# Hybrid block: adaptive norm, chunked linear recurrence, causal latent attention, gated projection

A Trainium2 kernel in Tile, and a series of changes to it. Each change is traced through the code, then its result is given.

The kernel normalises and modulates `x`, splits it into high and low float32r parts in `hTh` and `hTl`, and projects it with three matmuls per block, storing `r`, `k`, `v` and the gates in DRAM. Eight units of the recurrence then run, with `tmat`, `chain` and `post` as generators: `products`, `invert` and `tmat` prepare the triangular solve, `chain` carries the state through four trips of two chunks each, and `post` normalises and gates the result. Attention follows as a software pipeline of scores, softmax, transposes and `mix`, running `AHEAD` steps apart. The output projection accumulates each half of the columns in PSUM, adds the residual and applies the final norm. Tiles of one tag share `bufs` slots, and semaphores generated from the recorded reads and writes order the engines.

## The inputs

The reference program's inputs, by name, type and shape:

~~~text
x: float32 [1, 1024, 1024]
c: float32 [1, 1024]
positions: int32 [1, 1024]
norm_g: float32 [1, 1024]
w_ada: float32 [1, 1024, 3072]
b_ada: float32 [1, 3072]
w_in: float32 [1, 1024, 3360]
w_vmix_down: float32 [0, 1024, 32]
mu_shift: float32 [1, 1664]
mu_vmix: float32 [0, 32]
w0: float32 [1, 512]
w_decay_up: float32 [1, 64, 512]
a0: float32 [1, 512]
w_iclr_up: float32 [1, 64, 512]
v0: float32 [0, 512]
w_vmix_up: float32 [0, 32, 512]
k_k: float32 [1, 512]
k_a: float32 [1, 512]
r_k: float32 [1, 8, 64]
lnx_w: float32 [1, 512]
lnx_b: float32 [1, 512]
q_norm_g: float32 [1, 384]
kv_norm_g: float32 [1, 256]
w_uq: float32 [1, 384, 768]
w_ukv: float32 [1, 256, 1024]
w_out: float32 [1, 1024, 1024]
final_g: float32 [1024]
~~~

## The kernel

This version passes the check below. Parts that the changes do not touch are left out, as marked.

~~~python
import math
from contextlib import ExitStack, contextmanager
import numpy as np
import concourse.bass as bass
import concourse.tile as tile
from concourse import mybir
from concourse._compat import with_exitstack
F32 = mybir.dt.float32
F32R = mybir.dt.float32r
BF16 = mybir.dt.bfloat16
I32 = mybir.dt.int32
AF = mybir.ActivationFunctionType
ALU = mybir.AluOpType
AX = mybir.AxisListType
PSUM = bass.MemoryType.PSUM
DRAM = bass.MemoryType.DRAM
P = 128
S = 1024
D = 1024
NK = D // P
HALF = 512
H = 8
NP = 4
RW = 512
C = 64
NC_ = S // C
O_LORA = 1536
O_GR = 1664
O_CQ = 2176
O_CKV = 2560
O_KR = 2816
O_GM = 2848
EPS = 1e-6
GN_EPS = 64e-5
KAPPA = math.exp(-0.5)
QUICK = (20, 100)
BKR = 4
BV = 2
CB = {"GA": 10, "rq": 3, "KB": 2, "ST": 2, "N": 1}
AHEAD = 2
PTB = 3
ORDER = tuple((s, i) for s in range(2) for i in range(8))
EARLY = 58
AHS = (58, 59)
QKS = (1, 2, 3, 4, 5, 6, 8, 9, 10, 11, 12)
WRAW = 2
PREP = ((0, 0, 1, 2, 3, 15, 15), (4, 4, 5, 6, 7, 13, 13), (9, 9, 10, 11, 12, 14, 14), (0, 0, 1, 2, 3, 5, 5))
PROD = ((17, 19), (15, 18), (17, 21), (9, 13))
BONUS = (12, 1, 1)
TURN = ((2, 13, 14), (2, 5, 6), (2, 5, 6))
FETCH = (11, 8, 11, 1)
TMAT = ((16, 18), (15, 17), (15, 17), (13, 15))
POST = ((1, 1, 5, 5, 8), (0, 0, 9, 9, 13))
EVAC = 120
QT_ = 256
STEPS = (20, 20, 24, 24, 24, 24, 24, 24, 24, 24, 14)
RATE = (2.3, 2.2, 1.69, 1.69, 1.69, 1.69, 1.69, 1.69, 1.69, 1.69, 1)
SCALE = 96 ** -0.5
_COLS = [("c", 8), ("norm_g", 8), ("b_shift", 8), ("b_scale", 8), ("mu", 13), ("a0", 4), ("k_k", 4),
         ("k_a", 4), ("r_k", 4), ("lnx_w", 8), ("lnx_b", 8), ("q_g", 3), ("kv_g", 2),
         ("inv", 1), ("sgn", 1), ("hs_a", 1), ("hs_b", 1), ("ones", 1), ("pw", 1)]
_COL = {}
for _n, _k in _COLS:
    _COL[_n] = sum(k for _, k in _COLS[: len(_COL)])
NCOL = sum(k for _, k in _COLS)
_CST = [("ident", 128), ("blk", 128), ("cum", 128), ("m_a", 128), ("m_b", 128), ("caus", 128)]
_CS = {}
for _n, _k in _CST:
    _CS[_n] = (sum(k for _, k in _CST[: len(_CS)]), _k)
NCST = sum(k for _, k in _CST)
@with_exitstack
def hymba_kernel(ctx: ExitStack, tc: tile.TileContext, x, pos, cols, cst, winit, w_ada, b_gate, w_in, w_lora, w0,
                 w_uqn, w_uqr, w_k, w_v, w_out, final_g, out, dbg=None):
    nc = tc.nc
    V, A, G, T, SY = nc.vector, nc.scalar, nc.gpsimd, nc.tensor, nc.sync
    def tap(name, ap):
        if dbg is not None and name in dbg:
            SY.dma_start(dbg[name], ap)
    def pool(stack, name, bufs=1, **kw):
        if kw.get("space") is not DRAM:
            kw["reuse_waits"] = "tile"
        return stack.enter_context(tc.tile_pool(name=name, bufs=bufs, **kw))
    const = pool(ctx, "const")
    dram = pool(ctx, "dram", space=DRAM)
    colt = const.tile([P, NCOL], F32, name="colt")
    SY.dma_start(colt[:], cols)
    cstt = const.tile([P, NCST], F32, name="cstt")
    def col(name, i=0):
        return colt[:, _COL[name] + i: _COL[name] + i + 1]
    def cs(name):
        a, n = _CS[name]
        return cstt[:, a: a + n]
    ident = cs("ident")
    identb = const.tile([P, P], BF16, name="identb")
    causb = const.tile([P, P], BF16, name="causb")
    rs = [const.tile([P, 8], F32, name=f"rs{i}") for i in range(2)]
    d_cos = dram.tile([P, S], F32, name="d_cos")
    d_sin = dram.tile([P, S], F32, name="d_sin")
    d_gate = dram.tile([1, D], F32, name="d_gate")
    d_bv = [dram.tile([P, S], F32, name=f"d_bv{p}") for p in range(NP)]
    d_rkv = {(n, p): dram.tile([P, S], F32, name=f"d_{n}{p}") for n in "rkv" for p in range(NP)}
    d_y = [dram.tile([P, S], F32, name=f"d_y{p}") for p in range(NP)]
    d_gr = [dram.tile([P, S], F32, name=f"d_gr{p}") for p in range(NP)]
    d_gm = [dram.tile([P, S], F32, name=f"d_gm{p}") for p in range(NP)]
    d_c = [dram.tile([P, S], F32, name=f"d_c{p}") for p in range(5)]
    d_kr = dram.tile([2, 32, S], F32, name="d_kr")
    d_n = [dram.tile([32, 32, 32], F32, name=f"d_n{i}") for i in range(8)]
    d_w = [dram.tile([32, 32, 32], F32, name=f"d_w{i}") for i in range(8)]
    d_qr = dram.tile([2, H, 32, S], F32, name="d_qr")
# ... lines 110 to 114 left out
    hTh = [hpool.tile([P, S], F32R, name=f"hTh{k}") for k in range(NK)]
    hTl = [hpool.tile([P, S], F32R, name=f"hTl{k}") for k in range(NK)]
    w_in_r = w_in.rearrange("(k p) n -> p k n", p=P)
    def load_w(c0, m, dst=wpool, nb=4, src=wpool, nr=WRAW):
        parts = []
        for q in range(2):
            ks = slice(q * 4, q * 4 + 4)
            raw = src.tile([P, 4, P], F32, tag="wraw", name="wraw", bufs=nr)
            hi = dst.tile([P, 4, P], F32R, tag="whi", name="whi", bufs=nb - 1)
            lo = dst.tile([P, 4, P], F32R, tag="wlo", name="wlo", bufs=nb - 1)
            SY.dma_start(raw[:, :, :m], w_in_r[:, ks, c0:c0 + m])
            A.copy(hi[:, :, :m], raw[:, :, :m])
            G.tensor_tensor(lo[:, :, :m], raw[:, :, :m], hi[:, :, :m].bitcast(F32), ALU.subtract)
            parts.append((hi, lo))
        return parts
    def mm3(ps, m, w, hsl, k, first, last):
        hi, lo = w[k // 4]
        a, b = hTh[k][:, hsl], hTl[k][:, hsl]
        T.matmul(ps[:m], lhsT=hi[:, k % 4, :m], rhs=a, start=first, stop=False)
        T.matmul(ps[:m], lhsT=hi[:, k % 4, :m], rhs=b, start=False, stop=False)
        T.matmul(ps[:m], lhsT=lo[:, k % 4, :m], rhs=a, start=False, stop=last)
# ... lines 136 to 143 left out
    LW = lwp.tile([P, S], F32, name="LW")
    hpi = lwp.tile([P, 1], F32, name="hpi")
    V.memset(hpi[:], math.pi / 2)
    a0h = lwp.tile([P, 4], F32, name="a0h")
    V.tensor_scalar(a0h[:], colt[:, _COL["a0"]:_COL["a0"] + 4], 0.5, None, ALU.mult)
    kah = lwp.tile([P, 4], F32, name="kah")
    V.tensor_scalar(kah[:], colt[:, _COL["k_a"]:_COL["k_a"] + 4], 0.5, None, ALU.mult)
    kam = lwp.tile([P, 4], F32, name="kam")
    V.tensor_scalar(kam[:], kah[:], -1.0, 1.0, ALU.mult, ALU.add)
    omu = lwp.tile([P, 13], F32, name="omu")
# ... lines 154 to 158 left out
    def etile(nm):
        return evp.tile([P, HALF], F32, tag="e2", name=nm, bufs=3)
    def first(f):
        def g(*a):
            with tc.high_priority(offset=EVAC):
                f(*a)
        return g
    def evac_shift(ti, dest):
        carry = []
        @first
        def f(h, ps):
# ... lines 170 to 172 left out
            if h == 0:
                cy = evp.tile([P, 1], F32, tag="cy", name="cy", bufs=4)
# ... lines 175 to 185 left out
        return f
    def evac_gate(dst):
        @first
        def f(h, ps):
            tg = etile("tg")
            A.activation(tg[:], ps[:], AF.Tanh, scale=0.5)
            V.scalar_tensor_tensor(tg[:], tg[:], 1.0, ps[:], ALU.add, ALU.mult)
            SY.dma_start(dst[:, h * HALF:(h + 1) * HALF], tg[:])
        return f
    cc = colt[:, _COL["c"]:_COL["c"] + 8]
    csil = const.tile([P, 8], F32, name="csil")
# ... lines 197 to 200 left out
    GROUP = [(O_LORA, evac_shift(12, None)), (RW, evac_shift(4, ("k", 0))), (RW + P, evac_shift(5, ("k", 1)))]
    with ExitStack() as s0:
        st = pool(s0, "st0")
        xt = [ch.tile([P, D], F32, tag=t, name=f"xt{i}", bufs=CB[t])
              for i, t in enumerate(("rq", "rq", "rq", "KB", "KB", "ST", "ST", "N"))]
        bs1 = st.tile([P, 8], F32, name="bs1")
        V.tensor_scalar(bs1[:], colt[:, _COL["b_scale"]:_COL["b_scale"] + 8], 1.0, None, ALU.add)
        def load_ada(kt):
            parts = []
            for q in range(4):
                t = ch.tile([P, 2, 2, P], F32, tag="GA", name="wa", bufs=CB["GA"])
                for g in range(2):
                    SY.dma_start(t[:, :, g, :], w_ada_r[:, 2 * q:2 * q + 2, g * D + kt * P:g * D + (kt + 1) * P])
                parts += [t[:, 0], t[:, 1]]
            return parts
        def load_x(i):
            SY.dma_start(xt[i][:], x[i * P:(i + 1) * P, :])
            ss = st.tile([P, 1], F32, tag="ss", name="ss", bufs=8)
            A.activation(hTl[i][:], xt[i][:], AF.Square, accum_out=ss[:])
            V.tensor_scalar(ss[:], ss[:], 1.0 / D, EPS, ALU.mult, ALU.add)
            G.tensor_tensor(ss[:], ss[:], col("pw"), ALU.pow)
            V.tensor_scalar(xt[i][:], xt[i][:], ss[:], None, ALU.mult)
        def modulation(kt):
            w = wa.pop(kt)
            ma = st.tile([P, 2, P], F32, tag="ma", name="ma", bufs=2)
# ... lines 226 to 228 left out
            mp = psA.tile([P, 2], F32, tag="rp", name="mp")
            for g in range(2):
                T.matmul(mp[:, g:g + 1], lhsT=ma[:, g, :], rhs=col("ones"), start=True, stop=True)
            sc = st.tile([P, 2], F32, tag="sc", name="sc", bufs=3)
# ... lines 233 to 235 left out
        def turn_x(kt, h):
            hs = slice(h * HALF, (h + 1) * HALF)
            sc = scs[kt]
            tp = psA.tile([P, HALF], F32, tag="rp", name="tp")
            for j in range(4):
                T.transpose(tp[:, j * P:(j + 1) * P], xt[h * 4 + j][:, kt * P:(kt + 1) * P], ident)
            hf = st.tile([P, HALF], F32, tag="hf", name="hf", bufs=2)
            A.activation(hf[:], tp[:], AF.Identity, scale=sc[:, 1:2], bias=sc[:, 0:1])
            A.copy(hTh[kt][:, hs], hf[:])
            V.tensor_tensor(hTl[kt][:, hs], hf[:], hTh[kt][:, hs].bitcast(F32), ALU.subtract)
# ... lines 246 to 260 left out
        acc = [[(psM if m == 0 else psA).tile([P, HALF], F32, tag=t, name=f"acc{m}{h}", bufs=1 if m == 1 else 2)
# ... lines 262 to 281 left out
    def proj(c0, m, evac):
        def steps(w):
            for h in range(2):
                ps = psM.tile([P, HALF], F32, tag="mm", name="mm")
                for k in range(NK):
                    mm3(ps, m, w, slice(h * HALF, (h + 1) * HALF), k, k == 0, k == NK - 1)
                    if k == NK - 1:
                        evac(h, ps)
                    yield
        return lambda: load_w(c0, m), steps
    def shift_tile(p, nm):
        ti = {"r": 0, "k": 4, "v": 8}[nm] + p
        return proj(ti * P, P, evac_shift(ti, (nm, p)))
    def latent(which, c0, n, base):
        def ev(i):
            def f(h, ps):
# ... lines 298 to 302 left out
                sp = psM.tile([P, 4], F32, tag="mm", name="lps")
# ... lines 304 to 315 left out
    def scale_ckv():
        for h in range(2):
# ... lines 318 to 324 left out
            ps = psM.tile([P, HALF], F32, tag="mm", name="rps")
# ... lines 326 to 357 left out
    def rotate(x, n, hs, dst, tile=None, tabs=None):
        swap = [(i + 16) % 32 for i in range(32)]
        tile = tile or (lambda nm, dt=F32: evp.tile([P, HALF], dt, tag="e2", name=nm, bufs=3))
# ... lines 361 to 377 left out
    def krope():
        def ev(h, ps):
            hs = slice(h * HALF, (h + 1) * HALF)
            kr = etile("kraw")
            A.copy(kr[0:32], ps[0:32])
            rotate(kr, 32, hs, [d_kr[j, :, hs] for j in range(2)])
        return proj(O_KR, 32, ev)
    tm = pool(left, "tm")
    kbp = pool(top, "kbp", side="right")
    TTs = [ch.tile([P, 8, C], F32, name=f"TT{i}") for i in range(2)]
# ... lines 388 to 390 left out
    def t2(nm, shape=(P, 8, C)):
        return tm.tile(list(shape), F32, tag="t2", name=nm, bufs=5)
    def flat(t):
        return t[:].rearrange("p c t -> p (c t)")
    def pairs(un):
        return [(a, 2 * un["g"] + a, slice(a * QT_, (a + 1) * QT_)) for a in range(2)]
    def load_rkv(un, nm):
        t = (vp if nm == "v" else rkvp).tile([P, 2 * QT_], F32, tag="v" if nm == "v" else "kr", name=nm,
                                             bufs=BV if nm == "v" else BKR)
        for a, p, aq in pairs(un):
            assert (nm, p, un["t"] // 2) in stored, (nm, p, un)
            SY.dma_start(t[:, aq], d_rkv[nm, p][:, un["ts"]])
        return t
    def prep(un):
        cp = slice(un["g"] * 2 * P, (un["g"] + 1) * 2 * P)
        k = load_rkv(un, "k")
        wl = tm.tile([P, 2, P], F32, tag="wl", name="wl")
        SY.dma_start(wl[:].rearrange("p a n -> p (a n)"), w_lora[:, cp])
        w0b = tm.tile([P, 2, P], F32, tag="w0b", name="w0b")
# ... lines 410 to 414 left out
        ps = psA.tile([P, 4, P], F32, tag="rp", name="zps")
        aps = psA.tile([P, HALF], F32, tag="rp", name="aps")
# ... lines 417 to 431 left out
        ps = psA.tile([P, HALF], F32, tag="rp", name="nps")
# ... lines 433 to 435 left out
        rn = tm.tile([P, 8], F32, tag="rn", name="rn", bufs=2)
# ... lines 437 to 445 left out
        ps = psA.tile([P, 8, C], F32, tag="rp", name="cps")
        for i in range(4):
            T.matmul(flat(ps)[:, i * P:(i + 1) * P], lhsT=z[:, i, :], rhs=cs("cum"), start=True, stop=True)
        E = tm.tile([P, 8, C + 1], F32, tag="E", name="E")
# ... lines 450 to 453 left out
        eL = ch.tile([P, 8], F32, tag="eL", name="eL", bufs=4)
# ... lines 455 to 457 left out
        ps = psA.tile([P, HALF], F32, tag="rp", name="kps")
# ... lines 459 to 463 left out
        kb = kbp.tile([P, 8, 2, C], F32, tag="kb", name="kb", bufs=2)
        rq = ch.tile([P, 8, 2, C], F32, tag="rq", name="rq", bufs=CB["rq"])
# ... lines 466 to 469 left out
        un["kwr"] = kwr = tm.tile([P, HALF], F32, tag="kwr", name="kwr")
# ... lines 471 to 479 left out
    def bonus(un):
        ps = psA.tile([P, HALF], F32, tag="rp", name="bps")
        T.matmul(ps[:], lhsT=cs("blk"), rhs=un["kwr"][:], start=True, stop=True)
        v = un["v"] = load_rkv(un, "v")
        bv = t2("bv0", (P, HALF))
        V.tensor_tensor(bv[:], ps[:], v[:], ALU.mult)
        for a, p, aq in pairs(un):
            SY.dma_start(d_bv[p][:, un["ts"]], bv[:, aq])
    def products(un, q):
        kb, rq = un["kb"], un["rq"]
        pp = [psA.tile([P, 4, P], F32, tag="rp", name="gps") for _ in range(2)]
# ... lines 491 to 497 left out
        for s in range(2):
            mk = cs("m_b" if s else "m_a")
            ga = ch.tile([P, 4, P], F32, tag="GA", name="GA", bufs=CB["GA"])
# ... lines 501 to 505 left out
    def alloc_b(un):
        un["KB"] = ch.tile([P, 2, 8, C], F32, tag="KB", name="KB", bufs=CB["KB"])
        un["ST"] = ch.tile([P, 8, 2, C], F32, tag="ST", name="ST", bufs=CB["ST"])
    def turn_kb(un):
        ps = [psA.tile([P, 8, C], F32, tag="rt", name="tps") for _ in range(2)]
        for c in range(8):
            for s in range(2):
                rows = slice(s * 64, s * 64 + 64)
                T.transpose(ps[s][:, c, :], un["kb"][rows, c, :, :].rearrange("p a t -> p (a t)"), ident[rows, rows])
        for s in range(2):
            A.activation(un["KB"][:, s], ps[s][:], AF.Copy, scale=col("hs_b" if s else "hs_a"))
    def turn_v(un, q):
        qs = slice(q * 4, q * 4 + 4)
        ps = psA.tile([64, 4, P], F32, tag="rt", name="vps")
        for i in range(4):
            c = q * 4 + i
            T.transpose(ps[:, i, :], un["v"][:, c * C:(c + 1) * C], ident)
        A.copy(un["ST"][64:128, qs, 0, :], ps[:, :, 0:64])
        A.copy(un["ST"][0:64, qs, 1, :], ps[:, :, 64:128])
    def invert(un):
        i = un["n"]
        N = ch.tile([P, 32, 32], F32, tag="N", name="N", bufs=CB["N"])
        for q in range(4):
            SY.dma_start(N[q * 32:(q + 1) * 32], d_n[i][:])
        W = ch.tile([P, 8, 32], F32, tag="W", name="W")
        SY.dma_start(W[:].rearrange("p i t -> p (i t)"), winit)
        tp = ch.tile([P, 128], F32, tag="wtmp", name="wtmp")
        for u in range(31):
            n, m = u // 4 + 1, 31 - u
            t = tp[:, :n * m].rearrange("p (i t) -> p i t", i=n)
            V.tensor_tensor(t, W[:, 0:n, u:u + 1].to_broadcast([P, n, m]),
                            N[:, u:u + 1, u + 1:32].to_broadcast([P, n, m]), ALU.mult)
            V.tensor_tensor(W[:, 0:n, u + 1:32], W[:, 0:n, u + 1:32], t, ALU.subtract)
        d = d_w[i][:].rearrange("n (i q) t -> q n i t", q=4)
        for q in range(4):
            SY.dma_start(d[q], W[q * 32:(q + 1) * 32])
    def fetch(un):
        i = un["n"]
        TT = un["TT"] = TTs[i % 2]
        dw = d_w[i][:].rearrange("(s c b) i j -> s b i c j", s=2, b=2)
        W1 = ch.tile([P, 8, 32], F32, tag="W1", name="W1")
        T1 = un["T1"] = ch.tile([P, 8, 32], F32, tag="T1", name="T1")
        for s in range(2):
            a = s * 64
            SY.dma_start(W1[a:a + 32], dw[s, 0])
            SY.dma_start(TT[a + 32:a + 64, :, 32:64], dw[s, 1])
            SY.dma_start(TT[a:a + 32, :, 0:32], dw[s, 0])
            V.transpose(flat(T1)[a:a + 32], flat(W1)[a:a + 32])
    def tmat(un):
        GA, TT, T1 = un["GA"], un["TT"], un["T1"]
        ps = psA.tile([P, 8, 32], F32, tag="rt", name="y1ps")
        for c in range(8):
            for s in range(2):
                a = s * 64
                T.matmul(ps[a + 32:a + 64, c, :], lhsT=GA[s][c // 4][a:a + 32, c % 4, 32:64], rhs=T1[a:a + 32, c, :],
                         start=True, stop=True)
        Y1 = ch.tile([P, 8, 32], F32, tag="Y1", name="Y1")
        A.mul(Y1[32:64], ps[32:64], -1.0)
        V.tensor_scalar(Y1[96:128], ps[96:128], -1.0, None, ALU.mult)
        yield
        ps = psA.tile([P, 8, 32], F32, tag="rt", name="y2ps")
        for c in range(8):
            for s in range(2):
                a = s * 64
                T.matmul(ps[a:a + 32, c, :], lhsT=Y1[a + 32:a + 64, c, :], rhs=TT[a + 32:a + 64, c, 32:64],
                         start=True, stop=True)
        A.copy(TT[0:32, :, 32:64], ps[0:32])
        V.tensor_copy(TT[64:96, :, 32:64], ps[64:96])
        for q in range(2):
            A.copy(GA[0][q][0:64, :, 0:C], un["rq"][0:64, q * 4:q * 4 + 4, 0, :])
            A.copy(GA[1][q][64:128, :, 0:C], un["rq"][64:128, q * 4:q * 4 + 4, 0, :])
        yield
    @contextmanager
    def quick(un):
        with tc.high_priority(offset=QUICK[un["n"] > 5]):
            yield
    def chain(un, nxt):
        ST, GA, TT, KB, rq, eL = (un[n] for n in ("ST", "GA", "TT", "KB", "rq", "eL"))
        lo, hi = slice(0, 64), slice(64, 128)
        rows = (lo, hi)
        Sv = un.get("S")
        if Sv is None:
            G.memset(ST[0:64, 0:8:4, 0, :], 0.0)
            G.memset(ST[64:128, 0:8:4, 1, :], 0.0)
        ps = psA.tile([P, 3, 2, C], F32, tag="rc", name="rc", bufs=1)
        Y = un["Y"] = psA.tile([P, 8, C], F32, tag="ry", name="Y", bufs=1)
        for i in range(4):
            last = i == 3 and nxt is None
            cc = [a * 4 + i for a in range(2)]
            for a in range(2):
                for s in range(2):
                    T.matmul(ps[rows[s], 0, a, :], lhsT=GA[s][a][:, i, 0:C], rhs=ST[:, cc[a], s, :], start=True, stop=True)
            X = ch.tile([P, 2, C], F32, tag="X", name="X", bufs=2)
            with quick(un):
                A.copy(X[:], ps[:, 0])
            yield
            for a in range(2):
                for s in range(2):
                    T.matmul(ps[rows[s], 1, a, :], lhsT=TT[rows[s], cc[a], :], rhs=X[rows[s], a, :], start=True, stop=True)
            with quick(un):
                A.mul(ST[lo, i:8:4, 0, :], ps[lo, 1], -1.0)
                A.mul(ST[hi, i:8:4, 1, :], ps[hi, 1], -1.0)
            yield
            Sn = None if last else ch.tile([P, 2, C], F32, tag="S", name="S", bufs=2)
            for a in range(0 if last else 2):
                for s in range(2 if Sv else 0):
                    T.matmul(ps[rows[s], 2, a, :], lhsT=ident[rows[s], rows[s]], rhs=Sv[rows[s], a, :],
                             start=True, stop=False)
                for s in range(2):
                    T.matmul(ps[rows[s], 2, a, :], lhsT=KB[:, s, cc[a], :], rhs=ST[:, cc[a], s, :],
                             start=Sv is None, stop=True)
            if not last:
                dst, n = (ST, i + 1) if i < 3 else (nxt["ST"], 0)
                with quick(un):
                    for a in range(2):
                        for s in range(2):
                            A.mul(dst[rows[s], a * 4 + n, s, :], ps[rows[s], 2, a, :], eL[rows[s], cc[a]:cc[a] + 1])
                    for a in range(2):
                        A.mul(Sn[:, a], ps[:, 2, a], eL[:, cc[a]:cc[a] + 1])
            for a in range(2):
                for s in range(2 if Sv else 0):
                    T.matmul(Y[rows[s], cc[a], :], lhsT=rq[rows[s], cc[a], 1, :], rhs=Sv[rows[s], a, :],
                             start=True, stop=False)
                for s in range(2):
                    T.matmul(Y[rows[s], cc[a], :], lhsT=GA[s][a][:, i, C:2 * C], rhs=ST[:, cc[a], s, :],
                             start=Sv is None, stop=True)
            Sv = Sn
            if i == 3 and nxt:
                nxt["S"] = Sv
            yield
    def post(un):
        Y = un["Y"]
        ys = evp.tile([P, 8, C], F32, tag="p2", name="ys", bufs=2)
        A.copy(ys[:], Y[:])
        last = un["n"] == 7
        def fetched(nm, src):
            t = etile(nm) if last else evp.tile([P, HALF], F32, tag="p2", name=nm, bufs=2)
            for a, p, aq in pairs(un):
                SY.dma_start(t[:, aq], src[p][:, un["ts"]])
            return t
        early = [fetched("bv", d_bv), fetched("gr", d_gr)] if last else None
        s1 = evp.tile([P, 8], F32, tag="s1", name="s1")
        V.tensor_reduce(s1[:], ys[:], AX.X, ALU.add)
        V.tensor_scalar(s1[:], s1[:], 1.0 / C, None, ALU.mult)
        G.tensor_tensor(ys[:], ys[:], s1[:, :, None].to_broadcast([P, 8, C]), ALU.subtract)
        yield
        y2 = evp.tile([P, 8, C], F32, tag="p2", name="y2", bufs=2)
        A.activation(y2[:], ys[:], AF.Square)
        s2 = evp.tile([P, 8], F32, tag="s2", name="s2")
        V.tensor_reduce(s2[:], y2[:], AX.X, ALU.add)
        V.tensor_scalar(s2[:], s2[:], 1.0 / C, GN_EPS, ALU.mult, ALU.add)
        G.tensor_tensor(s2[:], s2[:], col("pw").to_broadcast([P, 8]), ALU.pow)
        G.tensor_tensor(ys[:], ys[:], s2[:, :, None].to_broadcast([P, 8, C]), ALU.mult)
        yield
        for q in range(2):
            p = 2 * un["g"] + q
            ps = (psM if last else psA).tile([64, 4, P], F32, tag="mm" if last else "rt", name="ytps")
            for i in range(4):
                T.transpose(ps[:, i, :], ys[:, q * 4 + i, :], ident)
            for s in range(2):
                rows = slice(s * 64, s * 64 + 64)
                A.activation(y2[rows, q * 4:q * 4 + 4, :], ps[:, :, rows], AF.Identity,
                             scale=col("lnx_w", 2 * p + s)[0:64], bias=col("lnx_b", 2 * p + s)[0:64])
            yield
        bv = early[0] if last else fetched("bv", d_bv)
        y2f = y2[:].rearrange("p c t -> p (c t)")
        G.tensor_tensor(y2f, bv[:], y2f, ALU.add)
        gr = early[1] if last else fetched("gr", d_gr)
        V.tensor_tensor(gr[:], y2f, gr[:], ALU.mult)
        for a, p, aq in pairs(un):
            SY.dma_start(d_y[p][:, un["ts"]], gr[:, aq])
        yield
    def gate_r(p):
        return proj(O_GR + p * P, P, evac_gate(d_gr[p]))
    def gate_m(p):
        return proj(O_GM + p * P, P, evac_gate(d_gm[p]))
    st2, st2b = ctx.enter_context(ExitStack()), ExitStack()
    lat = {}
    def split_to(hi, lo, src, hi_eng="act", lo_eng="dve"):
        if hi_eng == "act":
            A.copy(hi, src)
        else:
            G.tensor_scalar(hi, src, 1.0, 1.0, ALU.mult, ALU.mult)
        (V if lo_eng == "dve" else G).tensor_tensor(lo, src, hi.bitcast(F32), ALU.subtract)
    def load_c(n, base, nm):
        cpool[nm] = pool(st2, nm)
        chi, clo = [[cpool[nm].tile([P, S], F32R, tag="c", name=f"{nm}{w}{i}", bufs=2 * n) for i in range(n)] for w in "hl"]
        for h in range(2):
            hs = slice(h * HALF, (h + 1) * HALF)
            for i in range(n):
                t = etile("cr")
                SY.dma_start(t[:], d_c[base + i][:, hs])
                split_to(chi[i][:, hs], clo[i][:, hs], t[:])
        return chi, clo
    def load_up(w, g, n, c0, m, tag, raws, his, bufs=1):
        hi = his.tile([P, n, m], F32R, tag=tag + "h", name=tag + "h", bufs=bufs)
        lo = his.tile([P, n, m], F32R, tag=tag + "l", name=tag + "l", bufs=bufs)
        raw_ = []
        for k in range(n):
            raw_.append(raws(tag + "r")[:, :m])
            SY.dma_start(raw_[k], w[k * P:(k + 1) * P, c0:c0 + m])
        for k in range(n):
            raw = raw_[k]
            G.tensor_scalar(raw, raw, col(g, k), 1.0, ALU.mult, ALU.mult)
            split_to(hi[:, k], lo[:, k], raw)
        return hi, lo
    def up(ps, n, w, c0, m, ct, hs):
        hi, lo = w
        chi, clo = ct
        for k in range(n):
            T.matmul(ps, lhsT=hi[:, k, c0:c0 + m], rhs=chi[k][:, hs], start=k == 0, stop=False)
            T.matmul(ps, lhsT=hi[:, k, c0:c0 + m], rhs=clo[k][:, hs], start=False, stop=False)
            T.matmul(ps, lhsT=lo[:, k, c0:c0 + m], rhs=chi[k][:, hs], start=False, stop=k == n - 1)
            if k < n - 1:
                yield
    def load_qk(hp, raws=etile):
        return (load_up(w_k, "kv_g", 2, hp * P, P, "wk", raws, b1), load_up(w_uqn, "q_g", 3, hp * P, P, "wq", raws, b1))
    def heads_qk(hp, w, bank):
        wk, wq = w
        for n, w, ct, dst in ((2, wk, lat["ckv"], KT), (3, wq, lat["cq"], QT)):
            for h in range(2):
# ... lines 727 to 729 left out
                for s in range(2):
                    rows = slice(s * 64, s * 64 + 64)
                    t = dst[hp % 2]
                    evacs[:] = [A.copy(t[0:64, s, 0, hs], ps[rows]),
                                V.tensor_tensor(t[0:64, s, 1, hs], ps[rows], t[0:64, s, 0, hs].bitcast(F32), ALU.subtract)]
                yield
        for s in range(2):
            G.dma_start(QT[hp % 2][64:96, s], d_qr[:, 2 * hp + s].rearrange("j r t -> r j t"))
    KT, QT, evacs = [], [], []
    def qk_tiles(pool, b):
        KT.append(pool.tile([96, 2, 2, S], F32R, name=f"kt{b}"))
        QT.append(pool.tile([96, 2, 2, S], F32R, name=f"qt{b}"))
        for s in range(2):
            G.dma_start(KT[b][64:96, s], d_kr[:].rearrange("j r t -> r j t"))
    def latents():
        nonlocal b1
        left.close()
        b1 = pool(st2, "b1")
        lat["cq"] = load_c(3, 0, "cq")
        lat["wr"] = [load_up(w_uqr, "q_g", 3, 0, P, "wq", etile, b1)]
        yield
        top.close()
        lat["ckv"] = load_c(2, 3, "ckv")
        yield
    def values():
        nonlocal Vt
        right.close()
        Vt = pool(st2, "vt").tile([P, 8, NP, 2, 2, C], F32R, name="Vt")
        ckv = lat["ckv"]
        with ExitStack() as s2:
            b2 = pool(s2, "b2v")
            def raws(nm):
                return b2.tile([P, HALF], F32, tag="raw", name=nm, bufs=4)
            def qrope(i, h):
                hs = slice(h * HALF, (h + 1) * HALF)
                ps = psM.tile([P, HALF], F32, tag="mm", name="qrps")
                yield from up(ps[:], 3, lat["wr"][i], 0, P, lat["cq"], hs)
                q1 = b2.tile([P, HALF], F32, tag="q1", name="q1", bufs=2)
                A.copy(q1[:], ps[:])
                rotate(q1, P, hs, [d_qr[j, 4 * i:4 * i + 4, :, hs].rearrange("h r t -> (h r) t") for j in range(2)],
                       lambda nm, dt=F32: b2.tile([P, HALF], dt, tag=nm, name=nm, bufs=2), tabs)
                yield
# ... lines 772 to 774 left out
            for d in (d_cos, d_sin):
                tabs.append(b2.tile([P, S], F32, name="tabs", tag="tabs", bufs=2))
                SY.dma_start(tabs[-1][:], d[:])
            yield from qrope(0, 0)
            for i in range(8):
                ps = psM.tile([P, HALF], F32, tag="mm", name="vps")
                ts_ = slice(i * P, (i + 1) * P)
                for k in range(2):
                    T.matmul(ps[:], lhsT=ckv[0][k][:, ts_], rhs=wv[0][:, k, :], start=k == 0, stop=False)
                    T.matmul(ps[:], lhsT=ckv[0][k][:, ts_], rhs=wv[1][:, k, :], start=False, stop=False)
                    T.matmul(ps[:], lhsT=ckv[1][k][:, ts_], rhs=wv[0][:, k, :], start=False, stop=k == 1)
                    if k == 0:
                        yield
# ... lines 788 to 796 left out
        yield from heads_qk(0, w, lambda: psM.tile([P, HALF], F32, tag="mm", name="qkps"))
    cpool, Vt, b1 = {}, None, None
    units = [dict(n=i, g=i // 4, t=i % 4, ts=slice(i % 4 * QT_, (i % 4 + 1) * QT_)) for i in range(8)]
    def gate_row():
        for q in range(4):
            qs = slice(q * 256, (q + 1) * 256)
            gs = wpool.tile([1, 256], F32, tag="gs", name="gs")
            SY.dma_start(gs[:], b_gate[:, qs])
            ag = wpool.tile([P, 256], F32, tag="ag", name="ag")
            for e in range(8):
                wg = wpool.tile([P, 256], F32, tag="wg", name="wg", bufs=2)
# ... lines 808 to 815 left out
            gp = psM.tile([1, 256], F32, tag="mm", name="gp")
# ... lines 817 to 842 left out
    def late(n):
        return min(n, 2) + (n == 7)
    def after(n):
        at_ = {}
        def put(j, f):
            at_.setdefault(j, []).append(f)
# ... lines 849 to 913 left out
    rss = b1.tile([P, 8], F32, name="rss")
    V.tensor_scalar(rss[:], rs[0][:], SCALE, None, ALU.mult)
    rsn = b1.tile([P, 8], F32, name="rsn")
    V.tensor_scalar(rsn[:], rs[0][:], -SCALE, None, ALU.mult)
    PTs, probs, tail, ocs, od = {}, {}, [], {}, {}
    def scores(hp, s, i):
# ... lines 920 to 923 left out
        sp = psB.tile([P, S], F32, tag="s", name="sp", bufs=2)
# ... lines 925 to 933 left out
    def softmax_a(i, sp):
        n = (i + 1) * P
        mx = at.tile([P, 1], F32, tag="mx", name="mx", bufs=4)
        V.reduce_max(mx[:], sp[:, 0:n], axis=AX.X)
        V.tensor_scalar(mx[:], mx[:], rsn[:, i:i + 1], None, ALU.mult)
        return mx
    def softmax_b(i, sp, mx):
        n = (i + 1) * P
        pr = at.tile([P, S], F32, tag="pr", name="pr", bufs=3)
        sm = at.tile([P, 1], F32, tag="sm", name="sm", bufs=4)
        A.activation(pr[:, 0:n], sp[:, 0:n], AF.Exp, scale=rss[:, i:i + 1], bias=mx[:], accum_out=sm[:])
        V.reciprocal(sm[:], sm[:])
        for a in range(0, n, HALF):
            e = min(n, a + HALF)
            G.tensor_scalar(pr[:, a:e], pr[:, a:e], sm[:], 1.0, ALU.mult, ALU.mult)
        return pr
    def turn_pe(hp, s, i, j0, pr):
        m = min(4, i + 1 - j0)
        tp = psB.tile([P, 4, P], F32, tag="tp", name="tp", bufs=2)
        for j in range(m):
            T.transpose(tp[:, j, :], pr[:, (j0 + j) * P:(j0 + j + 1) * P], ident)
        return tp
    def turn_evac(hp, s, i, j0, tp):
        m = min(4, i + 1 - j0)
        g, b = i // 2, i % 2
        th, tl = PTs[hp, s, g][j0 // 4]
        bs = slice(b * P, (b + 1) * P)
        A.copy(th[:, 0:m, bs], tp[:, 0:m])
        V.tensor_tensor(tl[:, 0:m, bs], tp[:, 0:m], th[:, 0:m, bs].bitcast(F32), ALU.subtract)
    def mix(hp, s, g):
        nj = 2 * g + 2
        PT = PTs.pop((hp, s, g))
        op = ops[:, g % 2]
        for j in range(nj):
            a = P if j == nj - 1 else 0
            th, tl = PT[j // 4]
            lw = Vt[:, j, hp, s, :, :].rearrange("p a d -> p (a d)")
            T.matmul(op[:, a:256], lhsT=lw, rhs=th[:, j % 4, a:256], start=j == 0, stop=False)
            T.matmul(op[:, a:256], lhsT=lw, rhs=tl[:, j % 4, a:256], start=False, stop=j == nj - 1)
        return op
    def gate(hp, s, g, op):
# ... lines 975 to 978 left out
        if hp not in ocs:
            ocs[hp] = at.tile([P, S], F32, tag="oc", name="oc", bufs=1)
        oc = ocs[hp][:, gs]
        if s == 0:
            od[g] = at.tile([P, 256], F32, tag="od", name="od", bufs=4)
        ins = [A.copy(oc[main], op[rest]), A.copy(od[g][main], op[main])]
        if s == 1:
            ins += [G.tensor_tensor(oc, oc, od[g][:], ALU.add), G.tensor_tensor(yp[:, gs], oc, yp[:, gs], ALU.mult)]
        tail[:] = [i_.ins for i_ in ins]
    ops = psQ.tile([P, 2, 256], F32, name="op")
    seq = [(hp, s, i) for hp in range(NP) for s, i in ORDER]
    N = len(seq)
    wo, yh, yl = {}, {}, {}
    def load_wo(n, k, hi, lo, pool_=None, gb=None):
        ns = slice(n * HALF, (n + 1) * HALF)
        if gb is None:
            raw, g = etile("wor"), etile("gb")[:]
            SY.dma_start(g, d_gate[:, ns].to_broadcast([P, HALF]))
        else:
            raw, g = pool_.tile([P, HALF], F32, tag="wor", name="wor", bufs=2), gb[:, ns]
        SY.dma_start(raw[:], w_out[k * P:(k + 1) * P, ns])
        G.tensor_tensor(raw[:], raw[:], g, ALU.mult)
        split_to(hi, lo, raw[:])
        wo[n, k] = (hi, lo)
    def omm(ps, n, k, i, first, last):
        ts_ = slice(i * P, (i + 1) * P)
        hi, lo = wo[n, k]
        T.matmul(ps, lhsT=yh[k][:, ts_], rhs=hi, start=first, stop=False)
        T.matmul(ps, lhsT=yh[k][:, ts_], rhs=lo, start=False, stop=False)
        T.matmul(ps, lhsT=yl[k][:, ts_], rhs=hi, start=False, stop=last)
    def ctile(nm, name):
        return cpool[nm].tile([P, S], F32R, tag="c", name=name, bufs=6 if nm == "cq" else 4)
    def split_y(k):
        for h in range(2):
            hs = slice(h * HALF, (h + 1) * HALF)
            if k < 6:
                yr = etile("yr")
                SY.dma_start(yr[:], (d_y[k] if k < 4 else d_gm[k - 4])[:, hs])
                yr = yr[:]
            else:
                yr = yg[k - 4][:, hs]
            split_to(yh[k][:, hs], yl[k][:, hs], yr)
            yield
    def ahead():
        for k in range(4):
            if k < 2:
                t = ctile("cq", f"wo{k}")
                load_wo(0, k, t[:, 0:HALF], t[:, HALF:S])
                yield
            yh[k], yl[k] = (ctile("cq" if k > 1 else "ckv", f"y{w}{k}") for w in "hl")
            if k < 2:
                yield from split_y(k)
    fill, wqk, qk = None, {}, None
    with ExitStack() as behind:
        for i_ in evacs:
            behind.enter_context(tc.issue_after(i_.ins))
        wqk[1] = load_qk(1)
    with tc.high_priority(offset=0):
        for t in range(-AHEAD, N + 2):
            sp = mx = op = None
            if 0 <= t + AHEAD < N:
                hp, s, i = seq[t + AHEAD]
                if (t + AHEAD) % 16 == 0:
                    yg[hp] = yp_pool.tile([P, S], F32, name=f"yg{hp}", tag="yg", bufs=2)
                    SY.dma_start(yg[hp][:], d_gm[hp][:])
                    if qk is not None:
                        for _ in qk:
                            pass
                    qk = None
                sp = scores(hp, s, i)
            if sp is not None:
                hp, s, i = seq[t + AHEAD]
                mx = softmax_a(i, sp)
            if 0 <= t < N:
                hp, s, i = seq[t]
                if (hp, s, i // 2) not in PTs:
                    PTs[hp, s, i // 2] = [[at.tile([P, 4, 256], F32R, tag=f"PT{w}", name=f"PT{w}", bufs=PTB) for w in "hl"]
# ... lines 1056 to 1058 left out
                del probs[t]
            if t >= 2 and seq[t - 2][2] % 2 == 1:
                hp, s, i = seq[t - 2]
                op = mix(hp, s, i // 2)
            if sp is not None:
                probs[t + AHEAD] = softmax_b(seq[t + AHEAD][2], sp, mx)
            if op is not None:
                hp, s, i = seq[t - 2]
                gate(hp, s, i // 2, op)
                if t % 16 == 1 and hp < 2:
                    SY.dma_start(d_gm[hp][:], yg[hp][:])
            if t >= 0:
                k, r = divmod(t, 16)
                if r == 0 and k + 1 < NP:
                    qk = heads_qk(k + 1, wqk.pop(k + 1), lambda: psQ.tile([P, HALF], F32, tag="qk", name="qkps"))
                if qk is not None and r in QKS:
                    next(qk, None)
                if r == 13 and k + 2 < NP:
                    wqk[k + 2] = load_qk(k + 2)
                if t == EARLY:
                    fill = ahead()
# ... lines 1080 to 1086 left out
    for p in range(NP):
        tap(f"yg{p}", (yg[p] if p > 1 else d_gm[p])[:])
    o1a = pool(ctx, "o1a")
    o1 = pool(ctx, "o1b", side="right")
    psC = pool(ctx, "psC", 8, space=PSUM)
    late = ExitStack()
    for ins in tail:
        late.enter_context(tc.issue_after(ins))
    gb = o1.tile([P, D], F32, name="gb")
    SY.dma_start(gb[:], d_gate[:].to_broadcast([P, D]))
    for n in range(2):
        for k in range(2 - 2 * n, 8 - 2 * n):
            if n == 0:
                if k >= 4:
                    yh[k], yl[k] = (o1.tile([P, S], F32R, name=f"y{w}{k}") for w in "hl")
                for _ in split_y(k):
                    pass
            if n == 1 and k < 2:
                t = ctile("cq", f"wo{k}")
                t = t[:, 0:HALF], t[:, HALF:S]
            else:
                t = o1a.tile([P, 2, HALF], F32R, tag="wo", name="wo", bufs=8)
                t = t[:, 0], t[:, 1]
            load_wo(n, k, *t, o1, gb)
    late.close()
    fg = o1.tile([P, D], F32, name="fg")
    SY.dma_start(fg[:], final_g.to_broadcast([P, D]))
    G.tensor_scalar(fg[:], fg[:], math.sqrt(D), 1.0, ALU.mult, ALU.mult)
    pso = [psC.tile([P, HALF], F32, tag="po", name="po") for _ in range(8)]
    for k in range(8):
        for i in range(8):
            omm(pso[i][:], 0, k, i, k == 0, k == 7)
    xo, s0 = [], o1.tile([P, 8], F32, name="s0")
    def square(xr, acc):
        jk = evp.tile([P, HALF], F32, tag="p2", name="jk", bufs=2)
        A.activation(jk[:], xr[:], AF.Square, accum_out=acc)
    for i in range(8):
        xr = o1.tile([P, HALF], F32, name=f"xo{i}")
        SY.dma_start(xr[:], x[i * P:(i + 1) * P, 0:HALF])
        xo.append(xr)
        add = V.tensor_tensor(xr[:], xr[:], pso[i][:], ALU.add)
        square(xr, s0[:, i:i + 1])
        if i in (2, 4):
            with tc.issue_after(add.ins):
                t = o1.tile([P, 2, HALF], F32R, tag="wo", name="wo", bufs=2)
                load_wo(1, 5 + i // 2, t[:, 0], t[:, 1], o1, gb)
    for i in range(8):
        ps = psC.tile([P, HALF], F32, tag="po", name="po")
        for k in range(8):
            omm(ps[:], 1, k, i, k == 0, k == 7)
        xr = o1.tile([P, HALF], F32, tag="xr1", name="xr1", bufs=2)
        SY.dma_start(xr[:], x[i * P:(i + 1) * P, HALF:D])
        V.tensor_tensor(xr[:], xr[:], ps[:], ALU.add)
        ss = o1.tile([P, 1], F32, tag="oss", name="oss", bufs=2)
        square(xr, ss[:])
        V.tensor_scalar(ss[:], ss[:], s0[:, i:i + 1], D * EPS, ALU.add, ALU.add)
        G.tensor_tensor(ss[:], ss[:], col("pw"), ALU.pow)
        for n, t in enumerate((xo[i], xr)):
            ns = slice(n * HALF, (n + 1) * HALF)
            V.scalar_tensor_tensor(t[:], t[:], ss[:], fg[:, ns], ALU.mult, ALU.mult)
            SY.dma_start(out[i * P:(i + 1) * P, ns], t[:])
def _layout(inputs):
    f = {k: np.asarray(v) for k, v in inputs.items()}
    def c(v):
        return np.ascontiguousarray(v)
    def colpack(v):
        return v.reshape(-1, P).T
    def two(v):
        return np.repeat(v.reshape(H, 1, 64), 2, axis=1).reshape(-1)
# ... lines 1156 to 1163 left out
    parts["inv"] = np.tile(inv.astype(np.float32), 8)
    parts["sgn"] = np.tile(np.repeat(np.array([-1.0, 1.0], np.float32), 16), 4)
# ... lines 1166 to 1168 left out
    parts["pw"] = np.full(P, -0.5, np.float32)
    cols = c(np.concatenate([colpack(parts[n]) for n, _ in _COLS], axis=1).astype(np.float32, copy=False))
    i = np.arange(P)
    same = (i[:, None] // 64) == (i[None, :] // 64)
# ... lines 1173 to 1195 left out
def kernel(**inputs):
    import concourse.bacc as _bacc
    from concourse.bass_utils import run_bass_kernel_spmd as _run
    arrays = _layout(inputs)
    nc = _bacc.Bacc("TRN2", target_bir_lowering=False, num_devices=1)
    args = [nc.dram_tensor(f"in_{n}", a.shape, mybir.dt.from_np(a.dtype), kind="ExternalInput").ap()
            for n, a in arrays.items()]
    out = nc.dram_tensor("out_0", (S, D), F32, kind="ExternalOutput").ap()
    with tile.TileContext(nc) as tc:
        hymba_kernel(tc, *args, out)
    r = _run(nc, [{f"in_{n}": a for n, a in arrays.items()}], core_ids=[0])
    return r.results[0]["out_0"].reshape(1, S, D)
~~~

## The check

Each version is built for the chip and then run in the instruction-level simulator with its race detector on. The run must end, and the outputs must be finite and agree with the reference within bounds. A version can fail by a data race (a PSUM bank conflict among them), a semaphore race, a deadlock, NaN or inf, wrong values, a read of memory that it has not written, or a refusal by the build. The simulator fills memory that was never written with NaN and refuses most reads of bytes that still belong to an earlier tile. Tile gives a tile its slot at its first write; tiles of one tag take their slots in the order in which the code first writes them, while other ready work may be reordered; a deadlock over slots is found when the kernel is built.

## Change 1, to the kernel above

~~~diff
--- before.py
+++ after.py
@@ -637,13 +637,6 @@
         Y = un["Y"]
         ys = evp.tile([P, 8, C], F32, tag="p2", name="ys", bufs=2)
         A.copy(ys[:], Y[:])
-        last = un["n"] == 7
-        def fetched(nm, src):
-            t = etile(nm) if last else evp.tile([P, HALF], F32, tag="p2", name=nm, bufs=2)
-            for a, p, aq in pairs(un):
-                SY.dma_start(t[:, aq], src[p][:, un["ts"]])
-            return t
-        early = [fetched("bv", d_bv), fetched("gr", d_gr)] if last else None
         s1 = evp.tile([P, 8], F32, tag="s1", name="s1")
         V.tensor_reduce(s1[:], ys[:], AX.X, ALU.add)
         V.tensor_scalar(s1[:], s1[:], 1.0 / C, None, ALU.mult)
@@ -658,6 +651,7 @@
         G.tensor_tensor(ys[:], ys[:], s2[:, :, None].to_broadcast([P, 8, C]), ALU.mult)
         yield
         for q in range(2):
+            last = un["n"] == 7
             p = 2 * un["g"] + q
             ps = (psM if last else psA).tile([64, 4, P], F32, tag="mm" if last else "rt", name="ytps")
             for i in range(4):
@@ -667,10 +661,14 @@
                 A.activation(y2[rows, q * 4:q * 4 + 4, :], ps[:, :, rows], AF.Identity,
                              scale=col("lnx_w", 2 * p + s)[0:64], bias=col("lnx_b", 2 * p + s)[0:64])
             yield
-        bv = early[0] if last else fetched("bv", d_bv)
+        bv = evp.tile([P, HALF], F32, tag="p2", name="bv", bufs=2)
+        for a, p, aq in pairs(un):
+            SY.dma_start(bv[:, aq], d_bv[p][:, un["ts"]])
         y2f = y2[:].rearrange("p c t -> p (c t)")
         G.tensor_tensor(y2f, bv[:], y2f, ALU.add)
-        gr = early[1] if last else fetched("gr", d_gr)
+        gr = evp.tile([P, HALF], F32, tag="p2", name="gr", bufs=2)
+        for a, p, aq in pairs(un):
+            SY.dma_start(gr[:, aq], d_gr[p][:, un["ts"]])
         V.tensor_tensor(gr[:], y2f, gr[:], ALU.mult)
         for a, p, aq in pairs(un):
             SY.dma_start(d_y[p][:, un["ts"]], gr[:, aq])
@@ -730,12 +728,12 @@
                 for s in range(2):
                     rows = slice(s * 64, s * 64 + 64)
                     t = dst[hp % 2]
-                    evacs[:] = [A.copy(t[0:64, s, 0, hs], ps[rows]),
-                                V.tensor_tensor(t[0:64, s, 1, hs], ps[rows], t[0:64, s, 0, hs].bitcast(F32), ALU.subtract)]
+                    A.copy(t[0:64, s, 0, hs], ps[rows])
+                    V.tensor_tensor(t[0:64, s, 1, hs], ps[rows], t[0:64, s, 0, hs].bitcast(F32), ALU.subtract)
                 yield
         for s in range(2):
             G.dma_start(QT[hp % 2][64:96, s], d_qr[:, 2 * hp + s].rearrange("j r t -> r j t"))
-    KT, QT, evacs = [], [], []
+    KT, QT = [], []
     def qk_tiles(pool, b):
         KT.append(pool.tile([96, 2, 2, S], F32R, name=f"kt{b}"))
         QT.append(pool.tile([96, 2, 2, S], F32R, name=f"qt{b}"))
@@ -1029,10 +1027,7 @@
             if k < 2:
                 yield from split_y(k)
     fill, wqk, qk = None, {}, None
-    with ExitStack() as behind:
-        for i_ in evacs:
-            behind.enter_context(tc.issue_after(i_.ins))
-        wqk[1] = load_qk(1)
+    wqk[1] = load_qk(1)
     with tc.high_priority(offset=0):
         for t in range(-AHEAD, N + 2):
             sp = mx = op = None
@@ -1095,7 +1090,7 @@
     gb = o1.tile([P, D], F32, name="gb")
     SY.dma_start(gb[:], d_gate[:].to_broadcast([P, D]))
     for n in range(2):
-        for k in range(2 - 2 * n, 8 - 2 * n):
+        for k in range(2 - 2 * n, 8):
             if n == 0:
                 if k >= 4:
                     yh[k], yl[k] = (o1.tile([P, S], F32R, name=f"y{w}{k}") for w in "hl")
@@ -1105,7 +1100,8 @@
                 t = ctile("cq", f"wo{k}")
                 t = t[:, 0:HALF], t[:, HALF:S]
             else:
-                t = o1a.tile([P, 2, HALF], F32R, tag="wo", name="wo", bufs=8)
+                t = (o1 if (n, k) in ((1, 6), (1, 7)) else o1a).tile([P, 2, HALF], F32R, tag="wo", name="wo",
+                                                                    bufs=2 if (n, k) in ((1, 6), (1, 7)) else 8)
                 t = t[:, 0], t[:, 1]
             load_wo(n, k, *t, o1, gb)
     late.close()
~~~

The change has `post` fetch `bv` and `gr` late into `p2` tiles for every unit, takes `load_qk(1)` out from behind `evacs`, and loads `wo` blocks (1, 6) and (1, 7) in the early loop, keeping the later loads. Two things are to be checked: whether every `wo` tile in `o1` can get one of its two slots, and whether unit 7's four `p2` tiles fit two slots.

In `o1` the tag `"wo"` has `bufs=2` and four tiles: blocks (1, 6) and (1, 7) in the `n`, `k` loop, then both again at `i` equal to 2 and 4. The late calls rebind `wo[n, k]` before any `omm` with `n` equal to 1 is traced, so the last access to an early tile is the `V` subtraction inside `split_to`. Tiles three and four take those two slots, and no fifth exists. In `o1a` ten tiles share eight slots; the ninth waits for `omm` on block (0, 2), whose operands are all written earlier. The adds before the late loads need no `wo` block with `n` equal to 1, so no circle forms.

Unit 7 writes `p2` tiles in the order `ys`, `y2`, `bv`, `gr`. The transposes, which precede the `bv` load, are the last readers of `ys`, so `bv` takes its slot. `G.tensor_tensor(y2f, bv[:], y2f, ALU.add)` is the only reader of `bv`, and `gr` follows into that slot. Two tiles are live at most, and every wait is for earlier work. Dropping `evacs` removes ordering edges alone; the data dependences of `load_qk(1)` stay.

Verdict: it passes the check.

Result: the version passed the check.

## Change 2, on top of change 1

~~~diff
--- before.py
+++ after.py
@@ -614,14 +614,8 @@
                 for s in range(2):
                     T.matmul(ps[rows[s], 2, a, :], lhsT=KB[:, s, cc[a], :], rhs=ST[:, cc[a], s, :],
                              start=Sv is None, stop=True)
-            if not last:
-                dst, n = (ST, i + 1) if i < 3 else (nxt["ST"], 0)
                 with quick(un):
-                    for a in range(2):
-                        for s in range(2):
-                            A.mul(dst[rows[s], a * 4 + n, s, :], ps[rows[s], 2, a, :], eL[rows[s], cc[a]:cc[a] + 1])
-                    for a in range(2):
-                        A.mul(Sn[:, a], ps[:, 2, a], eL[:, cc[a]:cc[a] + 1])
+                    A.mul(Sn[:, a], ps[:, 2, a], eL[:, cc[a]:cc[a] + 1])
             for a in range(2):
                 for s in range(2 if Sv else 0):
                     T.matmul(Y[rows[s], cc[a], :], lhsT=rq[rows[s], cc[a], 1, :], rhs=Sv[rows[s], a, :],
@@ -1120,12 +1114,9 @@
         xr = o1.tile([P, HALF], F32, name=f"xo{i}")
         SY.dma_start(xr[:], x[i * P:(i + 1) * P, 0:HALF])
         xo.append(xr)
-        add = V.tensor_tensor(xr[:], xr[:], pso[i][:], ALU.add)
+        with tc.high_priority(offset=400):
+            V.tensor_tensor(xr[:], xr[:], pso[i][:], ALU.add)
         square(xr, s0[:, i:i + 1])
-        if i in (2, 4):
-            with tc.issue_after(add.ins):
-                t = o1.tile([P, 2, HALF], F32R, tag="wo", name="wo", bufs=2)
-                load_wo(1, 5 + i // 2, t[:, 0], t[:, 1], o1, gb)
     for i in range(8):
         ps = psC.tile([P, HALF], F32, tag="po", name="po")
         for k in range(8):
~~~

The change drops the scaled-state writes into `dst` in `chain`, moves the `Sn` scaling into the loop over `a`, and replaces the late `wo` loads with a priority on the `xr` add. Two things are to be checked: whether `ST[rows[s], cc[a], s, :]` holds the carried state when the `X` matmul reads it, and whether `wo[1, 6]` and `wo[1, 7]` are loaded before `omm` reads them.

The `X` matmul reads `ST[:, cc[a], s, :]`, all 128 rows. For `s` equal to 0, `turn_v` fills rows 64 to 127, and rows 0 to 63 carry the state. In unit 0 the memsets cover `0:8:4`, chunks 0 and 4, which trip 0 reads; its `A.mul(ST[lo, i:8:4, 0, :], ps[lo, 1], -1.0)` rewrites the same two. Trip 1 has `cc` equal to [1, 5]. With the `dst` writes gone, rows 0 to 63 of chunk 1 have no writer before this matmul, because the solve for chunks 1 and 5 comes after it.

Tag `"ST"` has two slots, first held by `xt[5]` and `xt[6]`, 4096 bytes per partition each, the size of an `ST` tile. Unit 0's tile follows into the slot of `xt[5]`.

Blocks (1, 6) and (1, 7) are loaded in the `n`, `k` loop, two tiles in two slots, so `omm` finds them. Later units also lack the handover into `nxt["ST"]`, but unit 0 is met first: its read touches bytes of `xt[5]` and is refused, and a chip would use stale activations.

Verdict: it reads memory that it has not written, or goes out of bounds.

Result: the version read memory that it had not written, or went out of bounds.

~~~text
RuntimeError: Attempt to read data for sbuf tensor ST_1238 (id: 201) accessed memory that's potentially conflicting with
  - xt5_187 (line 204, id: 40)
~~~

## Change 3, on top of change 1

~~~diff
--- before.py
+++ after.py
@@ -637,6 +637,13 @@
         Y = un["Y"]
         ys = evp.tile([P, 8, C], F32, tag="p2", name="ys", bufs=2)
         A.copy(ys[:], Y[:])
+        last = un["n"] == 7
+        def fetched(nm, src):
+            t = etile(nm) if last else evp.tile([P, HALF], F32, tag="p2", name=nm, bufs=2)
+            for a, p, aq in pairs(un):
+                SY.dma_start(t[:, aq], src[p][:, un["ts"]])
+            return t
+        early = [fetched("bv", d_bv), fetched("gr", d_gr)] if last else None
         s1 = evp.tile([P, 8], F32, tag="s1", name="s1")
         V.tensor_reduce(s1[:], ys[:], AX.X, ALU.add)
         V.tensor_scalar(s1[:], s1[:], 1.0 / C, None, ALU.mult)
@@ -1120,12 +1127,9 @@
         xr = o1.tile([P, HALF], F32, name=f"xo{i}")
         SY.dma_start(xr[:], x[i * P:(i + 1) * P, 0:HALF])
         xo.append(xr)
-        add = V.tensor_tensor(xr[:], xr[:], pso[i][:], ALU.add)
+        with tc.high_priority(offset=400):
+            V.tensor_tensor(xr[:], xr[:], pso[i][:], ALU.add)
         square(xr, s0[:, i:i + 1])
-        if i in (2, 4):
-            with tc.issue_after(add.ins):
-                t = o1.tile([P, 2, HALF], F32R, tag="wo", name="wo", bufs=2)
-                load_wo(1, 5 + i // 2, t[:, 0], t[:, 1], o1, gb)
     for i in range(8):
         ps = psC.tile([P, HALF], F32, tag="po", name="po")
         for k in range(8):
~~~

The change adds `early` fetches of `bv` and `gr` for unit 7 beside the existing `p2` loads, and replaces the late `wo` loads with a raised priority on the `xr` add. Two things are to be checked: whether the `e2` tiles written by `early` give back their slots, and whether `wo[1, 6]` and `wo[1, 7]` keep their loaded values in `o1` until `omm` reads them.

`early` is filled only when `un["n"]` is 7, through `etile`, whose tag `"e2"` has three slots. Each of its two tiles is written by two DMAs, one per entry of `pairs(un)`. No instruction reads either, because `bv` and `gr` are bound further down to new `p2` tiles, loaded again from `d_bv` and `d_gr`. A slot is released when every access to its tile is done, so these two return when their DMAs land, waiting on nothing later. The kernel above has the same fetches at this line feeding the output, so their sources are stored by then.

In `o1` the tag `"wo"` now has exactly two tiles, (1, 6) and (1, 7), for its two slots. Both are written in the `n`, `k` loop, and no later tile of that tag asks for a slot, so the values stay until the last `omm` with `n` equal to 1. The priority on the `xr` add alters ordering among ready work only: the add still waits for `pso[i]` and the `xr` DMA, and the eight `psC` slots pass on after it.

Verdict: it passes the check.

Result: the version passed the check.

## Change 4, on top of change 3

~~~diff
--- before.py
+++ after.py
@@ -571,9 +571,6 @@
                          start=True, stop=True)
         A.copy(TT[0:32, :, 32:64], ps[0:32])
         V.tensor_copy(TT[64:96, :, 32:64], ps[64:96])
-        for q in range(2):
-            A.copy(GA[0][q][0:64, :, 0:C], un["rq"][0:64, q * 4:q * 4 + 4, 0, :])
-            A.copy(GA[1][q][64:128, :, 0:C], un["rq"][64:128, q * 4:q * 4 + 4, 0, :])
         yield
     @contextmanager
     def quick(un):
@@ -584,9 +581,6 @@
         lo, hi = slice(0, 64), slice(64, 128)
         rows = (lo, hi)
         Sv = un.get("S")
-        if Sv is None:
-            G.memset(ST[0:64, 0:8:4, 0, :], 0.0)
-            G.memset(ST[64:128, 0:8:4, 1, :], 0.0)
         ps = psA.tile([P, 3, 2, C], F32, tag="rc", name="rc", bufs=1)
         Y = un["Y"] = psA.tile([P, 8, C], F32, tag="ry", name="Y", bufs=1)
         for i in range(4):
@@ -594,7 +588,11 @@
             cc = [a * 4 + i for a in range(2)]
             for a in range(2):
                 for s in range(2):
-                    T.matmul(ps[rows[s], 0, a, :], lhsT=GA[s][a][:, i, 0:C], rhs=ST[:, cc[a], s, :], start=True, stop=True)
+                    T.matmul(ps[rows[s], 0, a, :], lhsT=GA[s][a][rows[1 - s], i, 0:C], rhs=ST[rows[1 - s], cc[a], s, :],
+                             start=True, stop=Sv is None)
+                for s in range(2 if Sv else 0):
+                    T.matmul(ps[rows[s], 0, a, :], lhsT=rq[rows[s], cc[a], 0, :], rhs=Sv[rows[s], a, :],
+                             start=False, stop=True)
             X = ch.tile([P, 2, C], F32, tag="X", name="X", bufs=2)
             with quick(un):
                 A.copy(X[:], ps[:, 0])
@@ -614,14 +612,8 @@
                 for s in range(2):
                     T.matmul(ps[rows[s], 2, a, :], lhsT=KB[:, s, cc[a], :], rhs=ST[:, cc[a], s, :],
                              start=Sv is None, stop=True)
-            if not last:
-                dst, n = (ST, i + 1) if i < 3 else (nxt["ST"], 0)
                 with quick(un):
-                    for a in range(2):
-                        for s in range(2):
-                            A.mul(dst[rows[s], a * 4 + n, s, :], ps[rows[s], 2, a, :], eL[rows[s], cc[a]:cc[a] + 1])
-                    for a in range(2):
-                        A.mul(Sn[:, a], ps[:, 2, a], eL[:, cc[a]:cc[a] + 1])
+                    A.mul(Sn[:, a], ps[:, 2, a], eL[:, cc[a]:cc[a] + 1])
             for a in range(2):
                 for s in range(2 if Sv else 0):
                     T.matmul(Y[rows[s], cc[a], :], lhsT=rq[rows[s], cc[a], 1, :], rhs=Sv[rows[s], a, :],
@@ -630,20 +622,13 @@
                     T.matmul(Y[rows[s], cc[a], :], lhsT=GA[s][a][:, i, C:2 * C], rhs=ST[:, cc[a], s, :],
                              start=Sv is None, stop=True)
             Sv = Sn
-            if i == 3 and nxt:
-                nxt["S"] = Sv
-            yield
+            yield
+        if nxt:
+            nxt["S"] = Sv
     def post(un):
         Y = un["Y"]
         ys = evp.tile([P, 8, C], F32, tag="p2", name="ys", bufs=2)
         A.copy(ys[:], Y[:])
-        last = un["n"] == 7
-        def fetched(nm, src):
-            t = etile(nm) if last else evp.tile([P, HALF], F32, tag="p2", name=nm, bufs=2)
-            for a, p, aq in pairs(un):
-                SY.dma_start(t[:, aq], src[p][:, un["ts"]])
-            return t
-        early = [fetched("bv", d_bv), fetched("gr", d_gr)] if last else None
         s1 = evp.tile([P, 8], F32, tag="s1", name="s1")
         V.tensor_reduce(s1[:], ys[:], AX.X, ALU.add)
         V.tensor_scalar(s1[:], s1[:], 1.0 / C, None, ALU.mult)
~~~

The change computes `X` from half-row `GA`/`ST` matmuls plus `rq` times `Sv`, drops the state and `rq` copies and memsets, sets `nxt["S"]` after the loop, and removes `early`. Two things are to be checked: whether `nxt["S"]` is set before the next `chain` reads it, and whether each `ps[rows[s], 0, a, :]` group sums both terms from written operands with its accumulation bits intact.

`chain` yields three times per trip, twelve in all, and `nxt["S"] = Sv` now stands after the twelfth, run only when the generator is resumed again. Unit 0 meets a fault in its second trip, before that line matters.

`ps` takes 1536 bytes per partition, one bank. A `start=True` matmul clears bits only in the quadrants it writes: partitions 0 to 63 for `s` equal to 0, 64 to 127 for 1. The second terms of `a` equal to 0 precede the starts of `a` equal to 1, so the bits survive.

In trip 1, with `a` and `s` 0, the first matmul contracts rows 64 to 127 of `GA` and `ST`, the second rows 0 to 63 of `rq` and `Sv`. Both write 64 columns of `ps[0:64, 0, 0, :]`. `Sv` was scaled in trip 0, independently of the first matmul, and both matmuls are on one engine, so no cross-engine wait separates them. The Trainium skill, "TensorE: Matmul & The Clock Gate", says different row tiles run concurrently; its "PSUM — Partial Sum Buffer" says such writes to one bank and quadrant collide. The two terms race.

Verdict: it fails with a data race.

Result: the version failed with a data race.

~~~text
PsumBankConflict: PSUM bank conflict (core 0): PE WRITE(rc_1739) and the earlier PE WRITE(rc_1739) both use PSUM bank 2, partitions 0-31, and nothing orders them: the earlier instruction is PE instruction #687 and engine PE is only synchronized with PE instructions through #673. PSUM collision: two Tensor Engine matmuls from different row tiles (stationary operands at SBUF partitions 64 and 0, tiling mode 64x64) write the same PSUM bank quadrant (partitions 0-63 and 0-63) without ordering. The PE array runs different row tiles of one tiling mode concurrently; on trn2 this is NRT error 1004 (PSUM_COLLISION) at 4 or more fp32 columns per matmul and silently wrong sums at 1-2 columns. Order the two with a semaphore wait, or put them on different banks. (neuron-cc's scheduler fences such pairs, in a pass concourse does not run; Tile serializes the accesses to each PSUM bank.)
[cut]
~~~

## Change 5, on top of change 3

~~~diff
--- before.py
+++ after.py
@@ -571,9 +571,6 @@
                          start=True, stop=True)
         A.copy(TT[0:32, :, 32:64], ps[0:32])
         V.tensor_copy(TT[64:96, :, 32:64], ps[64:96])
-        for q in range(2):
-            A.copy(GA[0][q][0:64, :, 0:C], un["rq"][0:64, q * 4:q * 4 + 4, 0, :])
-            A.copy(GA[1][q][64:128, :, 0:C], un["rq"][64:128, q * 4:q * 4 + 4, 0, :])
         yield
     @contextmanager
     def quick(un):
@@ -584,9 +581,6 @@
         lo, hi = slice(0, 64), slice(64, 128)
         rows = (lo, hi)
         Sv = un.get("S")
-        if Sv is None:
-            G.memset(ST[0:64, 0:8:4, 0, :], 0.0)
-            G.memset(ST[64:128, 0:8:4, 1, :], 0.0)
         ps = psA.tile([P, 3, 2, C], F32, tag="rc", name="rc", bufs=1)
         Y = un["Y"] = psA.tile([P, 8, C], F32, tag="ry", name="Y", bufs=1)
         for i in range(4):
@@ -594,7 +588,11 @@
             cc = [a * 4 + i for a in range(2)]
             for a in range(2):
                 for s in range(2):
-                    T.matmul(ps[rows[s], 0, a, :], lhsT=GA[s][a][:, i, 0:C], rhs=ST[:, cc[a], s, :], start=True, stop=True)
+                    T.matmul(ps[rows[s], 0, a, :], lhsT=GA[s][a][rows[1 - s], i, 0:C], rhs=ST[rows[1 - s], cc[a], s, :],
+                             start=True, stop=Sv is None)
+                for s in range(2 if Sv else 0):
+                    T.matmul(ps[rows[s], 0, a, :], lhsT=rq[rows[s], cc[a], 0, :], rhs=Sv[rows[s], a, :],
+                             start=False, stop=True)
             X = ch.tile([P, 2, C], F32, tag="X", name="X", bufs=2)
             with quick(un):
                 A.copy(X[:], ps[:, 0])
@@ -630,20 +628,13 @@
                     T.matmul(Y[rows[s], cc[a], :], lhsT=GA[s][a][:, i, C:2 * C], rhs=ST[:, cc[a], s, :],
                              start=Sv is None, stop=True)
             Sv = Sn
-            if i == 3 and nxt:
-                nxt["S"] = Sv
-            yield
+            yield
+        if nxt:
+            nxt["S"] = Sv
     def post(un):
         Y = un["Y"]
         ys = evp.tile([P, 8, C], F32, tag="p2", name="ys", bufs=2)
         A.copy(ys[:], Y[:])
-        last = un["n"] == 7
-        def fetched(nm, src):
-            t = etile(nm) if last else evp.tile([P, HALF], F32, tag="p2", name=nm, bufs=2)
-            for a, p, aq in pairs(un):
-                SY.dma_start(t[:, aq], src[p][:, un["ts"]])
-            return t
-        early = [fetched("bv", d_bv), fetched("gr", d_gr)] if last else None
         s1 = evp.tile([P, 8], F32, tag="s1", name="s1")
         V.tensor_reduce(s1[:], ys[:], AX.X, ALU.add)
         V.tensor_scalar(s1[:], s1[:], 1.0 / C, None, ALU.mult)
~~~

The change computes `X` from half-row `GA`/`ST` matmuls plus `rq` times `Sv`, drops the `rq` copies and memsets but keeps the `dst` writes, sets `nxt["S"]` after the loop, and removes `early`. Two things are to be checked: whether the `dst` state in `ST` is replaced by the negated solve before any matmul reads those rows, and whether `nxt["S"]` is set before the next `chain` reads it.

Trip `i` still writes `dst[rows[s], a * 4 + n, s, :]`, the state for the next chunk pair. The new `X` matmuls read only `ST[rows[1 - s], cc[a], s, :]`, so they never touch those rows. In the next trip the two `A.mul(ST[...], ps[...], -1.0)` lines cover the same 64 rows of both chunks before the `KB` and `Y` matmuls read all 128. That place holds.

`nxt["S"] = Sv` follows the loop, after twelve yields. What decides comes earlier, in trip 1 of unit 0, the first trip where `Sv` exists.

There, for `a` and `s` equal to 0, the term from `GA` has its stationary operand on rows 64 to 127, and the term from `rq` on rows 0 to 63. Both are 64 by 64 and land in `ps[0:64, 0, 0, :]`, one bank and the same two quadrants. The second term's `Sv` comes from `A.mul` in trip 0, so waiting for it says nothing about the first term. The Trainium skill, "PSUM — Partial Sum Buffer", leaves ordering of different row tiles on one bank to software and reports a collision from four columns up. These write 64 columns unordered, which is a race.

Verdict: it fails with a data race.

Result: the version failed with a data race.

~~~text
PsumBankConflict: PSUM bank conflict (core 0): PE WRITE(rc_1739) and the earlier PE WRITE(rc_1739) both use PSUM bank 2, partitions 0-31, and nothing orders them: the earlier instruction is PE instruction #687 and engine PE is only synchronized with PE instructions through #666. PSUM collision: two Tensor Engine matmuls from different row tiles (stationary operands at SBUF partitions 64 and 0, tiling mode 64x64) write the same PSUM bank quadrant (partitions 0-63 and 0-63) without ordering. The PE array runs different row tiles of one tiling mode concurrently; on trn2 this is NRT error 1004 (PSUM_COLLISION) at 4 or more fp32 columns per matmul and silently wrong sums at 1-2 columns. Order the two with a semaphore wait, or put them on different banks. (neuron-cc's scheduler fences such pairs, in a pass concourse does not run; Tile serializes the accesses to each PSUM bank.)
[cut]
~~~
